# A change to a kernel

A Trainium2 kernel in raw Bass. Each change is traced through the code before it is run; then its result is given, and at the end why.

## The inputs

From the reference program:

~~~python
D_MODEL = 1024
BATCH = 1
SEQ = 256
DEPTH = 2
N_MIXERS = 2
N_META = 16
D_FF = 2816
CONV_WIDTH = 3
HEAD_DIM = 64
V_DIM = 2 * HEAD_DIM
N_HEADS = D_MODEL // (2 * HEAD_DIM)
ROT_DIM = HEAD_DIM // 4
ROPE_THETA = 500000.0
Q_BLOCK = 128
FRONT_PAD = Q_BLOCK - N_META
N_CONV_LAYERS = (DEPTH + N_MIXERS - 1) // N_MIXERS
N_ATTN_LAYERS = DEPTH // N_MIXERS
NORM_EPS = 1e-6
SUBLN_EPS = 1e-5
NEG_INF = -1e30
HGRN_HEADS = 4
HGRN_KEY = 128
HGRN_VAL = 128
HGRN_KW = HGRN_HEADS * HGRN_KEY
HGRN_VW = HGRN_HEADS * HGRN_VAL
HGRN_CHUNK = 64
POOL_WINDOWS = (2, 4, 8, 16)
POOL_GROUP = 128
POOL_WIDTH = POOL_GROUP * len(POOL_WINDOWS)
FOX_HEADS = 16
FOX_HEAD_DIM = 64
FOX_WIDTH = FOX_HEADS * FOX_HEAD_DIM
FOX_BLOCK = 128
EVEN_IN = 2 * HGRN_KW + 2 * HGRN_VW + 2 * POOL_WIDTH
EVEN_MIX = HGRN_VW + POOL_WIDTH
ODD_IN = 4 * FOX_WIDTH + FOX_HEADS
N_EVEN = (DEPTH + 1) // 2
N_ODD = DEPTH // 2
EPS = 1e-6
_drawn_inputs = setup_inputs
def setup_inputs(seed=0):
    out = dict(first_inputs(seed))
    for name, value in second_inputs(seed + 1).items():
        if name != "x":
            out[name + "_2"] = value
    return out
def setup_inputs(seed=0):
    import zlib
    import numpy as np
    out = dict(_drawn_inputs(seed))
    spreads = {}
    factors = {'attn_subln_g': 4.893,
     'ln_ffn2': 3.231,
     'norm_g_2': 5.641,
     'ada_b_2': 5.787,
     'hgrn_lb_2': 8.0,
     'hgrn_onorm_g_2': 8.0,
     'pool_scale_2': 8.0,
     'fox_b_f_2': 4.202,
     'fox_qnorm_g_2': 8.0,
     'fox_knorm_g_2': 8.0}
    for name, (base, spread) in spreads.items():
        noise = np.random.default_rng([zlib.crc32(name.encode()), seed]).standard_normal(out[name].shape)
        drawn = base * np.exp(spread * noise) if base else spread * noise
        out[name] = __import__('jax').numpy.asarray(drawn.astype(out[name].dtype))
    for name, factor in factors.items():
        out[name] = (out[name] * factor).astype(out[name].dtype)
    return out
~~~

## The kernel

This version passes the check below. Parts that the changes do not touch are left out, as marked.

~~~python
import numpy as np
import concourse.bass as bass
from concourse import mybir
from contextlib import ExitStack
F32 = mybir.dt.float32
F32R = mybir.dt.float32r
I32 = mybir.dt.int32
BF16 = mybir.dt.bfloat16
ALU = mybir.AluOpType
ACT = mybir.ActivationFunctionType
AX = mybir.AxisListType
P = 128
D = 1024
DC = D // P
META = 16
SEQ = 256
T = META + SEQ
FF = 2816
FC = FF // P
HALF = FC // 2
W8, W11 = DC * P, HALF * P
SLOTS = 4
HEADS = 8
# ... lines 24 to 30 left out
FIRST_QUAD = {}
_q = 0
for _name, _n in STAGES:
    FIRST_QUAD[_name] = _q
# ... lines 35 to 39 left out
    at = 0
# ... lines 41 to 48 left out
    return slice(META, T) if phase in REAL else slice(0, T)
def width(phase):
    return SEQ if phase in REAL else T
# ... lines 52 to 69 left out
        self.sem, self.total, self.phases, self.now = sem, 0, {}, {}
    def phase(self, name, steps, times=1):
        self.phases[name] = (self.total, steps, times)
        self.total += len(steps) * times
    def at(self, phase, step, i=0):
        base, steps, _ = self.phases[phase]
        return base + len(steps) * i + steps.index(step) + 1
    def step(self, phase, step):
        _, steps, _ = self.phases[phase]
        k = self.now.get(phase, 0)
        assert steps[k % len(steps)] == step, (phase, step, steps[k % len(steps)])
        self.now[phase] = k + 1
        return self.sem
def build(nc, w8, w11, ada_w, params_in, consts_in, masks_in, pool_w, bands_in, fl_w, x_in, out):
    ctx = ExitStack()
    with ctx:
# ... lines 86 to 89 left out
        raw = sb("raw", [P, SLOTS, W11])
        w_hi = sb("w_hi", [P, SLOTS, W11], F32R)
        w_lo = sb("w_lo", [P, SLOTS, W11], F32R)
# ... lines 93 to 96 left out
        a_hi = sb("a_hi", [P, FC, T], F32R)
        a_lo = sb("a_lo", [P, FC, T], F32R)
# ... lines 99 to 110 left out
        def part(at, n=T):
# ... lines 112 to 115 left out
        probs = part(0, 2 * (T + P + META)).rearrange("p (c k) -> p c k", c=2)
        at1, at2, atm, head_out = part(4, SEQ), arena[:, 4 * T + SEQ:4 * T + SEQ + P], part(6, SEQ), part(7, SEQ)
        ident_b, causal_b = (arena[:, 22 * T + i * 64:22 * T + i * 64 + 64].bitcast(BF16) for i in range(2))
        KA = P + META
# ... lines 120 to 148 left out
        band0 = flat_work[:, 0:4 * (P + META)].rearrange("p (g t) -> p g t", g=4)
        band1 = flat_work[:, 4 * (P + META):4 * T].rearrange("p (g t) -> p g t", g=4)
# ... lines 151 to 170 left out
        bank = [ctx.enter_context(nc.psum_tensor(f"bank{i}", [P, 512], F32)) for i in range(8)]
        STAT, ADA = bank[4], bank[5]
        raw_in = [sem(f"raw_in{s}") for s in range(SLOTS)]
        w_hi_ready, w_lo_ready, unit_done = sem("w_hi_ready"), sem("w_lo_ready"), sem("unit_done")
# ... lines 175 to 178 left out
        act, vec, pe, pool = (Steps(sem(n)) for n in ("scalar_steps", "vector_steps", "tensor_steps", "gpsimd_steps"))
# ... lines 180 to 202 left out
        ENTER_ACT = (["hi0", "sq0", "hi1", "sq1"] + [f"{a}{c + e}" for c in (2, 4, 6) for a in ("hi", "sq") for e in (0, 1)])
        ENTER_VEC = ["t0", "h0", "t1", "lo0", "h1", "t2", "lo1", "h2", "t4", "lo2", "lo3", "h4", "t6", "lo4", "lo5", "h6",
# ... lines 205 to 219 left out
        def declare_ffn(k):
            g, d = f"gu{k}", f"dn{k}"
            if k == 0:
                act.phase("pre0", [f"hi{c}" for c in range(DC)] + [f"sq{c}" for c in range(DC)])
                vec.phase("pre0", [f"lo{c}" for c in range(DC)])
            act.phase(g + "q", ["am"])
            declare_stat(f"pre{k}")
            act.phase(g + "r", ["silu0", "silu1", "hi0", "hi1"])
            vec.phase(g + "q", ["a0", "a1", "ar", "tg0", "ur0", "tg1", "ur1", "full0", "lo0", "full1", "lo1"])
            act.phase(g, ["am", "silu0", "hi0", "silu1", "hi1"], 10)
            vec.phase(g, ["tg0", "a0", "a1", "ar", "ur0", "full0", "lo0", "tg1", "ur1", "full1", "lo1"], 10)
            act.phase(d + "a", ["am"])
            act.phase(d, ["sq0", "f0", "sq1", "f1"], 4)
# ... lines 233 to 238 left out
        def declare_out1(n, res):
            act.phase(n, ["sq0", "f0", "sq1", "f1", "sq2", "f2", "sq3", "f3"], 2)
# ... lines 241 to 251 left out
        vec.phase("cin0", [a for u in range(4) for a in [f"e{u}"] + (["u0", "w20", "w10", "w00", "full0", "lo0"] if u == 2 else [])])
        for u in range(4, 4 * QUADS["cin"]):
            c = u // 3
            vec.phase(f"cin{u}", [f"e{u}"] + ([f"u{c}", f"w2{c}", f"w1{c}", f"w0{c}", f"full{c}", f"lo{c}"] if u % 3 == 2 else []))
        act.phase("conv", [f"hi{c}" for c in CH])
# ... lines 257 to 265 left out
        pool.phase("prea", ["tr0", "tr1", "tr2"])
        UNITS = SLOTS * QUADS["ain"]
        PERIODS = range(HEADS + 3)
        def head(h):
# ... lines 270 to 279 stand in the diff
                vec.phase(f"v{p}", ["v"])
            if head(p - 1):
                vec.phase(f"max{p - 1}", ["mA0", "mB0", "mA1", "mB1", "n"])
            if head(p - 2):
                vec.phase(f"full{p - 2}", ["full"])
        for p in PERIODS:
            if head(p) and p:
                act.phase(f"q{p}", ["q"])
            if p == 1:
                act.phase("preas", ["ln", "r"])
            if head(p - 3):
                act.phase(f"hi{p - 3}", ["hi"])
            if head(p) and p:
                act.phase(f"k{p}", ["k"])
            if head(p - 2):
                act.phase(f"at{p - 2}", ["atm", "at1", "at2"])
                act.phase(f"osq{p - 2}", ["osq"])
            if head(p - 1):
                act.phase(f"vn{p - 1}", ["vn", "vm"])
            if head(p - 2):
# ... lines 300 to 305 stand in the diff
            if head(p - 1) and p > 1:
                pe.phase(f"swap{p - 1}", ["pq", "pk"])
            if head(p - 2):
                pe.phase(f"tr{p - 2}", ["tr"])
                pe.phase(f"o{p - 2}", ["o"])
            if head(p - 1):
# ... lines 312 to 317 stand in the diff
        vec.phase("mod3", ["mod"])
        vec.phase("res3", ["t0", "h0", "t1", "h1", "t2", "h2", "t4", "h4", "t6", "h6"])
        def declare_pre(n):
            act.phase(n, names([("sq", c) for c in range(DC)]) + ["ln", "r"] + names([("hi", c) for c in range(DC)]))
            pe.phase(n, names([("ss", c) for c in range(DC)]))
            vec.phase(n, ["gs"] + names(lagged("t", "lo")))
# ... lines 324 to 327 left out
        act.phase("hg2", ["sq1", "hi0", "hi1"])
# ... lines 329 to 334 left out
        for a in (0, 2):
            HG_VEC += [f"on{a}", f"full{a}", f"on{a + 1}", f"full{a + 1}", f"lo{a}", f"lo{a + 1}"]
# ... lines 337 to 356 left out
        for p in FOX_PERIODS:
# ... lines 358 to 364 left out
            if pair(p - 3):
                act.phase(f"fhi{p - 3}", ["hi"])
# ... lines 367 to 377 left out
        for p in FOX_PERIODS:
# ... lines 379 to 381 left out
            if pair(p - 3):
                vec.phase(f"flo{p - 3}", ["lo"])
# ... lines 384 to 403 left out
        vec.phase("oout", ["h0", "h1", "h2", "h3"], 2)
# ... lines 405 to 408 left out
            name, first = GAIN[phase]
            return half_g[:, first, c:c + 1] if name == "half" else par(name, first + c)
        IN_PRE = {"gu0": "pre0", "cin": "prec", "gu1": "pre1", "gu2": "pre2", "ain": "prea", "gu3": "pre3",
                  "ein": "pree", "oin": "preo"}
# ... lines 413 to 419 stand in the diff
            body(0, True, False)
            with eng.Fori(1, n - 1) as j:
                body(j, False, False)
            body(n - 1, False, True)
        block = ctx.enter_context(nc.Block())
        @block.sync
        def _(sp):
# ... lines 427 to 434 left out
            def load(stage, i):
                src, n = (w11, W11) if wide(stage) else (w8, W8)
                q = FIRST_QUAD[stage] + i
                for s in range(SLOTS):
                    if not (isinstance(i, int) and q == 0):
                        sp.wait_ge(w_lo_ready, SLOTS * q - SLOTS + s + 1)
                    sp.dma_start(raw[:, s, 0:n],
                                 src[bass.ds(unit_base(stage) + SLOTS * i + s, 1), :, :].rearrange("a p n -> (a p) n")
                                 ).then_inc(raw_in[s], 16)
# ... lines 444 to 467 left out
            sp.wait_ge(vec.sem, vec.at("oout", "h3", 0))
            sp.dma_start(out[:, 0:4, :], h[:, 0:4, META:T]).then_inc(out_done, 16)
            for s in range(SLOTS):
                sp.wait_ge(vec.sem, vec.at("oout", f"h{s}", 1))
                sp.dma_start(out[:, 4 + s, :], h[:, 4 + s, META:T]).then_inc(out_done, 16)
# ... lines 473 to 485 stand in the diff
                    if nxt:
                        split_hi(nxt, 0, s)
                else:
                    split_hi(stage, i + 1, s)
# ... lines 490 to 504 left out
            def upper(phase, c):
                ts, n = toks(phase), width(phase)
                sc.activation(x_hi[:, c, 0:n], h[:, c, ts], ACT.Copy, scale=gain(phase, c)).then_inc(act.step(phase, f"hi{c}"), 1)
# ... lines 508 to 510 left out
            def enter(phase, stage):
                for step in ENTER_ACT:
                    c = int(step[2:])
                    if step[:2] == "hi":
# ... lines 515 to 518 left out
                    if step == "sq3":
                        split_hi(stage, 0, 3)
                for s in range(SLOTS):
                    if stage == "ain" and s == 3:
                        sc.wait_ge(unit_done, SLOTS * FIRST_QUAD["ain"] + 2)
                        sc.activation(q_raw[0], bank[4][:, 0:T], ACT.Copy).then_inc(act.step("first", "q"), 1)
                        sc.activation(k_raw[0], bank[6][:, 0:T], ACT.Copy).then_inc(act.step("first", "k"), 1)
                    split_hi(stage, 1, s)
# ... lines 527 to 529 left out
            def pre(phase, ready):
# ... lines 531 to 536 left out
                for c in range(DC):
                    sc.wait_ge(vec.sem, vec.at(phase, f"t{c}"))
                    sc.activation(x_hi[:, c, 0:n], xt[:, c % 2, 0:n], ACT.Identity, bias=mod[:, l, 0, c:c + 1]
                                  ).then_inc(act.step(phase, f"hi{c}"), 1)
            def ada(phase, i):
                sc.wait_ge(ada_in, 16 * i + 16)
                for c in range(DC):
                    last = sc.activation(ada_raw[:, c, :], ada_raw[:, c, :], ACT.Copy, scale=cond[:, c:c + 1])
                last.then_inc(act.step(phase, "am"), 1)
            def ffn(k):
# ... lines 547 to 554 left out
                def upper_a(phase, p, i):
                    sc.wait_ge(vec.sem, gu_step(vec, g, f"full{p}", i))
                    sc.activation(a_hi[:, bass.ds(2 * i + p, 1), 0:n].rearrange("p a t -> p (a t)"), u_t[:, p, 0:n], ACT.Copy
                                  ).then_inc(act.step(phase, f"hi{p}"), 1)
# ... lines 559 to 562 left out
                def gu_quad(i):
                    ada(g, 12 * k + i)
                    for p in range(2):
                        split_next(g, i, 2 * p)
                        silu(g, p, i)
                        split_next(g, i, 2 * p + 1)
# ... lines 569 to 576 left out
                def dn_quad(i):
                    q = FIRST_QUAD[d] + i
                    for p in range(2):
                        o = 2 * i + p
                        split_next(d, i, 2 * p)
# ... lines 582 to 585 left out
                        sc.activation(f[:, bass.ds(o, 1), 0:n].rearrange("p a t -> p (a t)"), bank[2 * p][:, 0:n],
                                      ACT.Copy, scale=half_g[:, first, bass.ds(o, 1)]).then_inc(act.step(d, f"f{p}"), 1)
                        if not (isinstance(i, int) and i == 3 and p == 1):
                            split_next(d, i, 2 * p + 1)
                quads(d, dn_quad)
                res_norm(f"res{k}")
            def evacuate(stage, n, t0=0):
                def quad(i):
                    q = FIRST_QUAD[stage] + i
                    for s in range(SLOTS):
                        sc.wait_ge(unit_done, SLOTS * q + s + 1)
                        sc.activation(arena[:, bass.ds((SLOTS * i + s) * n, n)], bank[s][:, t0:t0 + n], ACT.Copy
                                      ).then_inc(act.step(stage, f"e{s}"), 1)
                        split_next(stage, i, s)
                quads(stage, quad)
            def out1(stage, res):
                n = width(stage)
                for i in range(2):
                    q = FIRST_QUAD[stage] + i
                    for s in range(SLOTS):
                        o = SLOTS * i + s
                        sc.wait_ge(unit_done, SLOTS * q + s + 1)
                        if o >= 2:
# ... lines 609 to 615 stand in the diff
                def quad(i):
                    for s in range(SLOTS):
                        split_next(stage, i, s)
                quad(1)
# ... lines 620 to 634 left out
            for s in range(SLOTS):
                split_hi("gu0", 0, s)
                square("pre0", 2 * s)
                square("pre0", 2 * s + 1)
            for s in range(SLOTS):
                split_hi("gu0", 1, s)
# ... lines 641 to 643 left out
            def conv_upper(c):
                sc.wait_ge(vec.sem, vec.at("cin0" if c == 0 else f"cin{3 * c + 2}", f"full{c}"))
                sc.activation(a_hi[:, c, :], arena[:, (3 * c + 1) * T:(3 * c + 2) * T], ACT.Copy).then_inc(act.step("conv", f"hi{c}"), 1)
            conv_upper(0)
            for u in range(4, SLOTS * QUADS["cin"]):
                split_next("cin", u // SLOTS, u % SLOTS)
# ... lines 650 to 657 left out
            def att_done(u):
                sc.wait_ge(unit_done, SLOTS * FIRST_QUAD["ain"] + u + 1)
            def att_split(u):
                if u >= SLOTS:
                    split_next("ain", u // SLOTS, u % SLOTS)
            def raw_q(h):
                att_done(3 * h)
                sc.activation(q_raw[h % 2], (bank[3] if h == 1 else bank[3 * h % 2])[:, 0:T], ACT.Copy
                              ).then_inc(act.step(f"q{h}", "q"), 1)
            def raw_k(h):
                att_done(3 * h + 1)
                sc.activation(k_raw[h % 2], bank[(3 * h + 1) % 2][:, 0:T], ACT.Copy).then_inc(act.step(f"k{h}", "k"), 1)
            def attn_t(h):
                sc.wait_ge(pe.sem, pe.at(f"tr{h}", "tr"))
                sc.activation(atm[0:META, :], bank[7][0:META, 0:SEQ], ACT.Copy).then_inc(act.step(f"at{h}", "atm"), 1)
                sc.activation(at1, bank[7][:, SEQ:2 * SEQ], ACT.Copy).then_inc(act.step(f"at{h}", "at1"), 1)
                sc.activation(at2, bank[3][:, 0:P], ACT.Copy).then_inc(act.step(f"at{h}", "at2"), 1)
# ... lines 675 to 677 left out
            def values(h):
                sc.wait_ge(pe.sem, pe.at(f"s{h}", "vt"))
                sc.activation(vn[:, 0:2, :].rearrange("p a v -> p (a v)"), bank[5][:, 0:2 * P], ACT.Copy
                              ).then_inc(act.step(f"vn{h}", "vn"), 1)
                sc.activation(vn[0:META, 2, :], bank[5][0:META, 2 * P:3 * P], ACT.Copy).then_inc(act.step(f"vn{h}", "vm"), 1)
# ... lines 683 to 694 left out
            def upper_out(h):
                sc.wait_ge(vec.sem, vec.at(f"full{h}", "full"))
                sc.activation(a_hi[:, h, META:T], head_out, ACT.Copy).then_inc(act.step(f"hi{h}", "hi"), 1)
            for p in PERIODS:
                u = 3 * p
                if head(p) and p:
                    raw_q(p)
                    att_split(u)
                if p == 1:
                    token_norm("prea", bank[4])
                if head(p - 3):
                    upper_out(p - 3)
                if head(p) and p:
                    raw_k(p)
                    att_split(u + 1)
                if head(p - 2):
                    attn_t(p - 2)
                if head(p):
                    att_split(u + 2)
                if head(p - 2):
                    out_square(p - 2)
                if head(p - 1):
                    values(p - 1)
                if head(p - 2):
# ... lines 719 to 724 stand in the diff
            split_hi("ein", 0, 3)
            pre("pree", lambda c: vec.at("res3", h_step(c)))
            sc.preload_act_table(ACT.Sigmoid)
            def hg_done(v):
                sc.wait_ge(unit_done, SLOTS * FIRST_QUAD["ein"] + v + 1)
            def hg_split(v):
                split_next("ein", v // SLOTS - 1, v % SLOTS)
            def hg_evict(v):
                hg_done(v)
                func = ACT.Sigmoid if v < 4 else ACT.Copy if v < 8 else ACT.Silu
# ... lines 735 to 747 left out
            sc.activation(xt[:, :, 0:256], bank[5][:, :].rearrange("p (a b) -> p a b", a=2), ACT.Copy
                          ).then_inc(act.step("hg", "s2"), 1)
            def hg_tokens(name, j, at, src, v):
                hg_done(v)
                sc.activation(arena[:, (at + 2 * j) * SEQ:(at + 2 * j + 2) * SEQ], src[:, :], ACT.Copy
                              ).then_inc(act.step("hg", f"{name}{j}"), 1)
            def hg_pooled(j):
                sc.wait_ge(pe.sem, pe.at("hg", f"po{j}"))
                sc.activation(pool_a[:, 2 * j:2 * j + 2, :].rearrange("p a b -> p (a b)"), bank[2 + j][:, :], ACT.Copy
                              ).then_inc(act.step("hg", f"po{j}"), 1)
            def hg_upper(phase, c):
                sc.wait_ge(vec.sem, vec.at("hg", f"full{c}"))
                sc.activation(a_hi[:, c, 0:SEQ], hg[4 + c % 4], ACT.Copy).then_inc(act.step(phase, f"hi{c}"), 1)
# ... lines 761 to 794 left out
            def out2(stage):
                for i in range(2):
                    for s in range(SLOTS):
                        split_next(stage, i, s)
            out2("eout")
            pre("preo", lambda c: vec.at("eout", f"h{c % 4}", c // 4))
            sc.activation(flw_hi[:, :, :], flw[:, :, :], ACT.Copy).then_inc(act.step("fl0", "whi"), 1)
            def lower_half(u):
                sc.wait_ge(unit_done, SLOTS * FIRST_QUAD["oin"] + u + 1)
                sc.activation(fox_unit(u), fox_bank(u)[:, SEQ:2 * SEQ], ACT.Copy).then_inc(act.step(f"c{u}", "c"), 1)
# ... lines 805 to 811 left out
            def fox_probs_t(j):
                for e in range(2):
                    sc.wait_ge(pe.sem, pe.at(f"ft{j}", f"t{e}"))
                    sc.activation(probs_t[:, e, :], bank[(7, 3)[e]][:, 0:3 * P], ACT.Copy).then_inc(act.step(f"ft{j}", f"t{e}"), 1)
            def fox_values(j):
# ... lines 817 to 819 left out
                sc.activation(vn[:, 0:2, :].rearrange("p a v -> p (a v)"), bank[2][:, 0:2 * P], ACT.Copy
# ... lines 821 to 829 left out
            def fox_upper(j):
                sc.wait_ge(vec.sem, vec.at(f"ff{j}", "full"))
                sc.activation(a_hi[:, j, 0:SEQ], xt[:, 1, 0:SEQ], ACT.Copy).then_inc(act.step(f"fhi{j}", "hi"), 1)
            def fox_split_hi(u):
                split_next("oin", u // SLOTS, u % SLOTS)
# ... lines 835 to 865 left out
                    fox_split_hi(u + 2)
                if pair(p - 1):
                    fox_values(p - 1)
                    fox_exps(p - 1)
# ... lines 870 to 880 stand in the diff
                    nxt = stage_after(stage)
                    if nxt:
                        split_lo(nxt, 0, s)
                else:
                    split_lo(stage, i + 1, s)
# ... lines 886 to 893 left out
            def pre(phase):
# ... lines 895 to 900 left out
                for what, c in lagged("t", "lo"):
                    if what == "t":
                        if c >= 2:
                            own(phase, f"lo{c - 2}")
                        ve.scalar_tensor_tensor(xt[:, c % 2, 0:n], h[:, c, ts], gs[:, l, c:c + 1], r_t[:, 0:n], ALU.mult, ALU.mult
                                                ).then_inc(vec.step(phase, f"t{c}"), 1)
                    else:
                        ve.wait_ge(act.sem, act.at(phase, f"hi{c}"))
                        ve.scalar_tensor_tensor(x_lo[:, c, 0:n], xt[:, c % 2, 0:n], mod[:, l, 0, c:c + 1],
                                                x_hi[:, c, 0:n].bitcast(F32), ALU.add, ALU.subtract
                                                ).then_inc(vec.step(phase, f"lo{c}"), 1)
# ... lines 912 to 920 left out
            def lower(phase, c):
                ts, n = toks(phase), width(phase)
                ve.wait_ge(act.sem, act.at(phase, f"hi{c}"))
                ve.scalar_tensor_tensor(x_lo[:, c, 0:n], h[:, c, ts], gain(phase, c), x_hi[:, c, 0:n].bitcast(F32),
                                        ALU.mult, ALU.subtract).then_inc(vec.step(phase, f"lo{c}"), 1)
            def enter(res, phase, stage):
                ts, n = toks(phase), width(phase)
                ve.wait_ge(act.sem, act.at(res, "r"))
                for step in ENTER_VEC:
# ... lines 930 to 932 left out
                    elif step[0] == "h":
# ... lines 934 to 936 left out
                split_lo(stage, 0, 3)
# ... lines 938 to 942 left out
            def ffn(k):
# ... lines 944 to 964 left out
                def lower_a(phase, p, i):
                    at = bass.ds(2 * i + p, 1)
                    ve.wait_ge(act.sem, gu_step(act, g, f"hi{p}", i))
                    ve.tensor_tensor(a_lo[:, at, 0:n].rearrange("p a t -> p (a t)"), u_t[:, p, 0:n],
                                     a_hi[:, at, 0:n].rearrange("p a t -> p (a t)").bitcast(F32), ALU.subtract
                                     ).then_inc(vec.step(phase, f"lo{p}"), 1)
                for s in range(SLOTS):
                    split_lo(g, 1, s)
                ada(g + "q", 0, 0, act.at(g + "q", "am"))
                ve.wait_ge(act.sem, act.at(f"pre{k}s", "r"))
                ve.wait_ge(unit_done, SLOTS * FIRST_QUAD[g] + SLOTS)
# ... lines 976 to 982 left out
                def gu_quad(i):
                    q = FIRST_QUAD[g] + i
                    for p in range(2):
                        ve.wait_ge(unit_done, SLOTS * q + 2 * p + 1)
                        gate(g, p, bank[2 * p])
                        split_next(g, i, 2 * p)
# ... lines 989 to 991 left out
                        ve.wait_ge(vec.sem, gu_step(vec, g, f"lo{p}", i - 1))
                        up(g, p, bank[2 * p + 1])
                        full(g, p, i)
                        split_next(g, i, 2 * p + 1)
# ... lines 996 to 1000 left out
                def dn_quad(i):
                    for s in range(SLOTS):
                        if not (isinstance(i, int) and i == 3 and s == 3):
                            split_next(d, i, s)
# ... lines 1005 to 1007 left out
            def add_halves(stage):
                def quad(i):
                    q = FIRST_QUAD[stage] + i
                    for s in range(SLOTS):
                        part = arena[:, bass.ds((SLOTS * i + s) * SEQ, SEQ)]
                        ve.wait_ge(act.sem, act.at(stage, f"e{s}", i))
                        ve.tensor_tensor(part, part, bank[s][:, 0:SEQ], ALU.add).then_inc(vec.step(stage, f"d{s}"), 1)
                        split_next(stage, i, s)
# ... lines 1016 to 1022 stand in the diff
                             ).then_inc(vec.step("setup", "lam"), 1)
            for k, (name, first) in enumerate([("ln_ffn1", 8), ("ln_ffn2", 8), ("ln_ffn1", 24), ("ln_ffn2", 24)]):
                ve.tensor_scalar(half_g[:, k, :], par(name, first, 8), 0.5, None, ALU.mult
# ... lines 1026 to 1033 left out
            ve.tensor_tensor(lb3[:, 0, :], row[0], lbm[:, :], ALU.subtract).then_inc(vec.step("setup", "lb1"), 1)
            ve.tensor_tensor(lb3[:, 1:3, :], prm[:, PARAMS["hgrn_lb"][0] + 4:PARAMS["hgrn_lb"][0] + 12].rearrange("p (r c) -> p r c", r=2),
                             lbm[:, :].unsqueeze(1).broadcast_to([P, 2, 4]), ALU.subtract).then_inc(vec.step("setup", "lb2"), 1)
# ... lines 1037 to 1047 left out
            ve.tensor_tensor(neg_lam[:, :], lam_exp[:, 1:2], lam_exp[:, 0:1], ALU.subtract).then_inc(vec.step("setup", "lamd"), 1)
# ... lines 1049 to 1052 left out
            for s in range(SLOTS):
                split_lo("gu0", 0, s)
# ... lines 1055 to 1071 left out
            def conv_lower(phase, c):
                ve.wait_ge(act.sem, act.at("conv", f"hi{c}"))
                ve.tensor_tensor(a_lo[:, c, :], arena[:, (3 * c + 1) * T:(3 * c + 2) * T], a_hi[:, c, :].bitcast(F32),
                                 ALU.subtract).then_inc(vec.step(phase, f"lo{c}"), 1)
            for s in range(SLOTS):
                split_lo("cin", 1, s)
            ve.wait_ge(act.sem, act.at("precs", "r"))
            ve.wait_ge(unit_done, SLOTS * FIRST_QUAD["cin"] + SLOTS)
# ... lines 1080 to 1084 left out
            for u in range(SLOTS, SLOTS * QUADS["cin"]):
                ve.wait_ge(unit_done, SLOTS * FIRST_QUAD["cin"] + u + 1)
# ... lines 1087 to 1089 left out
                split_next("cin", u // SLOTS, u % SLOTS)
# ... lines 1091 to 1100 left out
            for s in range(SLOTS):
                split_lo("ain", 1, s)
# ... lines 1103 to 1109 left out
            def att_split(u):
                if u >= SLOTS:
                    split_next("ain", u // SLOTS, u % SLOTS)
            def rope(h):
                b = h % 2
                qr, qx = q_raw[b][:, META:T], q_x[:, 0:SEQ]
                ve.wait_ge(act.sem, act.at(*((f"k{h}", "k") if h else ("first", "k"))))
                ve.tensor_tensor(q_rot[b][:, 0:SEQ], qr, cos_r[:, META:T], ALU.mult).then_inc(vec.step(f"rope{h}", "qc"), 1)
                ve.tensor_tensor(k_rot[b], k_raw[b], cos_r, ALU.mult).then_inc(vec.step(f"rope{h}", "kc"), 1)
                ve.wait_ge(pe.sem, pe.at(f"swap{h}", "pk"))
                ve.tensor_tensor(qx, bank[5][:, 0:SEQ], sin_r[:, META:T], ALU.mult).then_inc(vec.step(f"rope{h}", "qx"), 1)
# ... lines 1121 to 1125 left out
            def value(h):
                ve.wait_ge(unit_done, SLOTS * FIRST_QUAD["ain"] + 3 * h + 3)
# ... lines 1128 to 1138 left out
            def softmax(h):
                r = small[:, 24:28]
                ve.wait_ge(act.sem, act.at(f"e{h}", "eB1"))
                ve.reciprocal(r, small[:, 16:20]).then_inc(vec.step(f"soft{h}", "r"), 1)
                own(f"soft{h}", "r")
                ve.tensor_scalar(r[:, 2:4], r[:, 2:4], neg_lam[:, :], None, ALU.mult).then_inc(vec.step(f"soft{h}", "l"), 1)
                own(f"soft{h}", "l")
                for b, (at, n) in enumerate(((0, KA), (KA, T))):
                    e0, e1 = probs[:, 0, at:at + n], probs[:, 1, at:at + n]
                    ve.tensor_scalar(e1, e1, r[:, 2 + b:3 + b], None, ALU.mult).then_inc(vec.step(f"soft{h}", "bA" if b == 0 else "bB"), 1)
                    own(f"soft{h}", "bA" if b == 0 else "bB")
                    ve.scalar_tensor_tensor(e0, e0, r[:, b:b + 1], e1, ALU.mult, ALU.add
                                            ).then_inc(vec.step(f"soft{h}", "aA" if b == 0 else "aB"), 1)
            def full_out(h):
                ve.wait_ge(act.sem, act.at(f"on{h}", "r"))
                if h:
                    own(f"lo{h - 1}", "lo")
                ve.scalar_tensor_tensor(head_out, bank[3][:, P:P + SEQ], sub_g[:, :], r_t[:, 0:SEQ], ALU.mult, ALU.mult
                                        ).then_inc(vec.step(f"full{h}", "full"), 1)
            def lower_out(h):
# ... lines 1159 to 1172 stand in the diff
                    att_split(u + 1)
                    value(p)
                    att_split(u + 2)
                if head(p - 1):
                    maxima(p - 1)
                if head(p - 2):
# ... lines 1179 to 1181 left out
            evac_out1("aout")
# ... lines 1183 to 1186 left out
            for c in (0, 1, 2, 4, 6):
                normed("res3", c, SEQ)
                added("res3", c, slice(META, T), SEQ)
            split_lo("ein", 0, 3)
# ... lines 1191 to 1194 left out
            def hg_split(v):
                split_next("ein", v // SLOTS - 1, v % SLOTS)
# ... lines 1197 to 1268 left out
            def hg_out(a):
                ve.wait_ge(act.sem, act.at(f"hn{a // 2}", "r"))
                e = (a % 2) * SEQ
                own("hg", f"lo{4 + a}")
# ... lines 1273 to 1276 left out
            def hg_lower(phase, c):
                ve.wait_ge(act.sem, act.at(phase, f"hi{c}"))
                ve.tensor_tensor(a_lo[:, c, 0:SEQ], hg[4 + c % 4], a_hi[:, c, 0:SEQ].bitcast(F32), ALU.subtract
                                 ).then_inc(vec.step("hg", f"lo{c}"), 1)
# ... lines 1281 to 1300 left out
            def out2(stage, l):
                for i in range(2):
                    q = FIRST_QUAD[stage] + i
                    for s in range(SLOTS):
                        split_next(stage, i, s)
                        c = SLOTS * i + s
                        ve.wait_ge(unit_done, SLOTS * q + s + 1)
                        ve.scalar_tensor_tensor(h[:, c, META:T], out1_bank(stage, i, s)[:, 0:SEQ], mod[:, l, 2, c:c + 1],
                                                h[:, c, META:T], ALU.mult, ALU.add).then_inc(vec.step(stage, f"h{s}"), 1)
# ... lines 1310 to 1312 left out
            ve.tensor_tensor(flw_lo[:, :, :], flw[:, :, :], flw_hi[:, :, :].bitcast(F32), ALU.subtract).then_inc(vec.step("fl0", "wlo"), 1)
# ... lines 1314 to 1318 left out
            def fox_split_lo(u):
                split_next("oin", u // SLOTS, u % SLOTS)
            z, nz, az = (pool_a[0:16, i, :] for i in range(3))
            ls, cum, ncum = (pool_b[0:16, i, :] for i in (1, 0, 3))
            for u in range(GATES):
# ... lines 1324 to 1332 left out
                if u == 4:
                    ve.wait_ge(act.sem, act.at("fl", "ln"))
                    ve.scalar_tensor_tensor(ls, z, 0.0, pool_b[0:16, 0, :], ALU.min, ALU.subtract).then_inc(vec.step("cum", "logf"), 1)
# ... lines 1336 to 1377 left out
            def fox_lower(j):
                ve.wait_ge(act.sem, act.at(f"fhi{j}", "hi"))
                ve.tensor_tensor(a_lo[:, j, 0:SEQ], xt[:, 1, 0:SEQ], a_hi[:, j, 0:SEQ].bitcast(F32), ALU.subtract
                                 ).then_inc(vec.step(f"flo{j}", "lo"), 1)
# ... lines 1382 to 1468 left out
        def _(te):
            def product(dst, s, w, rhs_hi, rhs_lo, first, last):
                a = w * P
                te.matmul(dst, w_hi[:, s, a:a + P], rhs_hi, start=first, stop=False)
                te.matmul(dst, w_hi[:, s, a:a + P], rhs_lo, start=False, stop=False)
                return te.matmul(dst, w_lo[:, s, a:a + P], rhs_hi, start=False, stop=last)
# ... lines 1475 to 1518 left out
            def first_quad(phase, stage, n, dsts=(bank[4], bank[6], bank[7])):
                q = FIRST_QUAD[stage]
                te.wait_ge(w_lo_ready, SLOTS * q + 3)
                def lower(k):
                    te.wait_ge(vec.sem, vec.at(phase, f"lo{k}"))
# ... lines 1524 to 1527 left out
                for k in range(DC):
                    te.wait_ge(act.sem, act.at(phase, f"hi{k}"))
                    for s in range(3):
                        te.matmul(dsts[s][:, 0:n], w_hi[:, s, k * P:(k + 1) * P], x_hi[:, k, 0:n], start=k == 0, stop=False)
                        te.matmul(dsts[s][:, 0:n], w_lo[:, s, k * P:(k + 1) * P], x_hi[:, k, 0:n], start=False, stop=False)
# ... lines 1533 to 1537 left out
            def second_quad(phase, stage, n, free):
                q = FIRST_QUAD[stage] + 1
# ... lines 1540 to 1549 left out
            def later_quads(stage, n, free):
                def quad(i):
                    q = FIRST_QUAD[stage] + i
# ... lines 1553 to 1565 left out
            def lo_ready(phase):
                return lambda k: (vec.sem, vec.at(phase, f"lo{k}"))
            def ada(k, units):
                for i in units:
# ... lines 1570 to 1579 left out
            def ffn(k):
# ... lines 1581 to 1585 left out
                def dn_quad(i):
                    q = FIRST_QUAD[d] + i
                    for s in range(SLOTS):
                        te.wait_ge(w_lo_ready, SLOTS * q + s + 1)
                        p = s // 2
                        if isinstance(i, int) and i == 0:
                            if s == 0:
                                te.wait_ge(vec.sem, vec.at(g, "lo0", 9))
                            if s == 1:
                                te.wait_ge(vec.sem, vec.at(g, "lo1", 9))
                        elif s % 2 == 0:
# ... lines 1597 to 1599 left out
                        for kk in range(HALF):
                            kc = HALF * (s % 2) + kk
                            last = product(bank[2 * p][:, 0:n], s, kk, a_hi[:, kc, 0:n], a_lo[:, kc, 0:n],
# ... lines 1603 to 1614 left out
            def out1(stage, res_, ready=None, k_ready=None):
                project(stage, width(stage), a_hi, a_lo, lambda s, i: (act.sem, act.at(stage, f"f{s}", i)),
# ... lines 1617 to 1623 left out
            for s, dst in enumerate((bank[4], bank[6], bank[7], bank[3])):
                te.wait_ge(w_lo_ready, s + 1)
                for k in range(DC):
                    if s == 0:
                        te.wait_ge(vec.sem, vec.at("pre0", f"lo{k}"))
                    last = product(dst[:, 0:T], s, k, x_hi[:, k, 0:T], x_lo[:, k, 0:T], k == 0, k == DC - 1)
# ... lines 1630 to 1635 left out
            for u in range(8, SLOTS * QUADS["cin"]):
                te.wait_ge(w_lo_ready, SLOTS * FIRST_QUAD["cin"] + u + 1)
                te.wait_ge(*cin_free(u - 4))
                unit("cin", bank[u % SLOTS], u % SLOTS, T)
            out1("cout", "resc", k_ready=lambda k: (vec.sem, vec.at("cin0" if k == 0 else f"cin{3 * k + 2}", f"lo{k}")))
# ... lines 1641 to 1645 left out
            def ain_unit(u):
                te.wait_ge(w_lo_ready, SLOTS * FIRST_QUAD["ain"] + u + 1)
# ... lines 1648 to 1654 left out
            def swapped(h):
# ... lines 1656 to 1660 left out
                te.matmul(bank[5][:, 0:SEQ], con("ropeswap"), q_raw[h % 2][:, META:T], start=True, stop=True
# ... lines 1662 to 1664 left out
            def scores(h):
# ... lines 1666 to 1677 left out
                te.transpose(bank[5][:, 0:P], v_t[b][:, META:KA], ident)
                te.transpose(bank[5][:, P:2 * P], v_t[b][:, KA:T], ident)
                te.transpose(bank[5][0:META, 2 * P:3 * P], v_t[b][:, 0:META], ident).then_inc(pe.step(f"s{h}", "vt"), 1)
            def attn_t(h):
                te.wait_ge(vec.sem, vec.at(f"soft{h}", "aB"))
                if h:
                    te.wait_ge(vec.sem, vec.at(f"full{h - 1}", "full"))
                a, b = probs[:, 0, 0:KA], probs[:, 0, KA:KA + T]
                te.transpose(bank[7][0:META, 0:P], a[:, 0:META], ident)
                te.transpose(bank[7][0:META, P:SEQ], b[:, 0:META], ident)
                te.transpose(bank[7][:, SEQ:SEQ + P], a[:, META:KA], ident)
                te.transpose(bank[7][:, SEQ + P:2 * SEQ], b[:, META:KA], ident)
                te.transpose(bank[3][:, 0:P], b[:, KA:T], ident).then_inc(pe.step(f"tr{h}", "tr"), 1)
            def head_sum(h):
                te.wait_ge(act.sem, act.at(f"at{h}", "at2"))
                te.wait_ge(act.sem, act.at(f"vn{h}", "vm"))
                dst = bank[3][:, P:P + SEQ]
                te.matmul(dst, vn[0:META, 2, :], atm[0:META, :], start=True, stop=False)
                te.matmul(dst, vn[:, 0, :], at1, start=False, stop=False)
                te.matmul(dst[:, P:SEQ], vn[:, 1, :], at2, start=False, stop=True).then_inc(pe.step(f"o{h}", "o"), 1)
# ... lines 1698 to 1704 stand in the diff
                    te.wait_ge(vec.sem, vec.at(f"lo{k}", "lo"))
                    for s in units:
                        last = product(out1_bank("aout", 0, s)[:, 0:SEQ], s, k, a_hi[:, k, META:T], a_lo[:, k, META:T],
# ... lines 1708 to 1713 stand in the diff
            te.wait_ge(pool.sem, pool.at("prea", "tr2"))
            te.matmul(bank[4][:, 0:T], ones[:, :], sq8[:, 0, :], start=True, stop=True).then_inc(pe.step("prea", "ss"), 1)
            ain_unit(5)
            scores(0)
            for p in range(2, HEADS):
# ... lines 1719 to 1721 left out
                attn_t(p - 2)
# ... lines 1723 to 1726 left out
            last = HEADS - 1
            swapped(last)
            te.wait_ge(vec.sem, vec.at(f"v{last}", "v"))
            aout_part((0, 1), range(0, 5))
            attn_t(last - 1)
            te.wait_ge(vec.sem, vec.at(f"rope{last}", "kx"))
            aout_part((2,), range(0, 5))
            head_sum(last - 1)
# ... lines 1735 to 1754 stand in the diff
                    last.then_inc(unit_done, 1)
                res_last("resa", act.at("aout", "sq3", 1))
            aout_last()
            first_quad("pre3", "gu3", SEQ)
# ... lines 1759 to 1761 left out
            def hg_unit(v):
                te.wait_ge(w_lo_ready, SLOTS * FIRST_QUAD["ein"] + v + 1)
# ... lines 1764 to 1766 left out
            def hg_tokens(dst, v, blk):
                te.wait_ge(w_lo_ready, SLOTS * FIRST_QUAD["ein"] + v + 2)
# ... lines 1769 to 1771 left out
                for k in range(DC):
                    ks = slice(k * P, (k + 1) * P)
                    te.matmul(out_, x_hi[:, k, ts], w_hi[:, s:s + 2, ks], start=k == 0, stop=False)
                    te.matmul(out_, x_lo[:, k, ts], w_hi[:, s:s + 2, ks], start=False, stop=False)
                    last = te.matmul(out_, x_hi[:, k, ts], w_lo[:, s:s + 2, ks], start=False, stop=k == DC - 1)
# ... lines 1777 to 1791 left out
            def hg_pooled(j):
                te.wait_ge(act.sem, act.at("hg", f"eu{j}"))
                for e in range(2):
                    g = 2 * j + e
                    dst = bank[2 + j][:, e * SEQ:(e + 1) * SEQ]
                    u0, u1 = (hg[16 + 2 * j + blk][:, e * P:(e + 1) * P] for blk in range(2))
                    te.matmul(dst[:, 0:P + META], u0, band0[:, g, :], start=True, stop=False)
                    te.matmul(dst[:, P:P + META], u1, band1[:, g, 0:META], start=False, stop=True)
                    last = te.matmul(dst[:, P + META:SEQ], u1, band1[:, g, META:P], start=True, stop=True)
# ... lines 1801 to 1824 left out
            def eout_part(units, chunks):
                for s in units:
                    te.wait_ge(w_lo_ready, SLOTS * FIRST_QUAD["eout"] + s + 1)
                for k in chunks:
                    te.wait_ge(vec.sem, vec.at("hg", f"lo{k}"))
                    for s in units:
                        last = product(out1_bank("eout", 0, s)[:, 0:SEQ], s, k, a_hi[:, k, 0:SEQ], a_lo[:, k, 0:SEQ],
# ... lines 1832 to 1871 left out
            for s in range(SLOTS):
                te.wait_ge(w_lo_ready, SLOTS * FIRST_QUAD["eout"] + SLOTS + s + 1)
                if s == 3:
                    te.wait_ge(vec.sem, vec.at("eout", "h0", 0))
                for k in range(DC):
                    last = product(out1_bank("eout", 1, s)[:, 0:SEQ], s, k, a_hi[:, k, 0:SEQ], a_lo[:, k, 0:SEQ], k == 0, k == DC - 1)
                last.then_inc(unit_done, 1)
            pre("preo")
            def fox_project(u):
                te.wait_ge(w_lo_ready, SLOTS * FIRST_QUAD["oin"] + u + 1)
# ... lines 1882 to 1886 left out
            def fox_first():
                te.wait_ge(w_lo_ready, SLOTS * FIRST_QUAD["oin"] + 3)
                for k in range(DC):
                    te.wait_ge(vec.sem, vec.at("preo", f"lo{k}"))
# ... lines 1891 to 1932 left out
            def oout_part(units, pairs):
                for s in units:
                    te.wait_ge(w_lo_ready, SLOTS * FIRST_QUAD["oout"] + s + 1)
                for k in pairs:
                    te.wait_ge(vec.sem, vec.at(f"flo{k}", "lo"))
# ... lines 1938 to 1978 left out
            for s in range(SLOTS):
                te.wait_ge(w_lo_ready, SLOTS * FIRST_QUAD["oout"] + SLOTS + s + 1)
                if s == 3:
                    te.wait_ge(vec.sem, vec.at("oout", "h0", 0))
# ... lines 1983 to 2090 left out
~~~

## The check

Each version is built for the chip and then run in the instruction-level simulator with its race detector on. The run must end, and the outputs must be finite and agree with the reference within bounds. A version can fail by a data race, a semaphore race, a deadlock, NaN or inf, wrong values, a read of memory that it has not written, or a refusal by the build. The simulator fills memory that was never written with NaN and refuses most reads of bytes that still belong to an earlier tile.

## Change 1, to the kernel above

~~~diff
--- before.py
+++ after.py
@@ -270,10 +270,12 @@
             return 0 <= h < HEADS
         vec.phase("att", ["ib", "cb", "cr", "sr"])
         for p in PERIODS:
+            if head(p - 2):
+                vec.phase(f"soft{p - 2}", ["r", "l", "bA", "aA", "bB", "aB"])
+            if p == HEADS + 1:
+                vec.phase("early", ["lo0", "lo1"])
             if head(p - 3):
                 vec.phase(f"lo{p - 3}", ["lo"])
-            if head(p - 2):
-                vec.phase(f"soft{p - 2}", ["r", "l", "bA", "aA", "bB", "aB"])
             if head(p - 1):
                 vec.phase(f"rope{p - 1}", ["qc", "kc", "qx", "kx", "qs", "ks"])
             if head(p):
@@ -300,6 +302,8 @@
                 act.phase(f"on{p - 2}", ["ln", "r"])
             if head(p - 1):
                 act.phase(f"e{p - 1}", ["eA0", "eB0", "eA1", "eB1"])
+            if p == HEADS:
+                act.phase("early", ["hi0", "hi1"])
         pe.phase("swap0", ["pq", "pk"])
         pe.phase("prea", ["ss"])
         for p in PERIODS:
@@ -312,6 +316,8 @@
                 pe.phase(f"s{p - 1}", ["s0", "s1", "vt"])
             if head(p - 2):
                 pe.phase(f"oss{p - 2}", ["oss"])
+            if p == HEADS:
+                pe.phase("early", ["u0", "u1"])
         declare_out1("aout", "resa")
         declare_enter("pre3")
         declare_ffn(3)
@@ -413,7 +419,9 @@
         def out1_bank(stage, i, s):
             if stage == "eout":
                 return bank[((6, 7, 0, 1), (2, 3, 5, 6))[i][s]]
-            if stage in ("aout", "oout"):
+            if stage == "aout":
+                return bank[((0, 1, 2, 5), (4, 6, 3, 7))[i][s]]
+            if stage == "oout":
                 return bank[((0, 1, 2, 5), (3, 6, 7, 0))[i][s]]
             return bank[s]
         def one_behind(eng, n, body):
@@ -473,13 +481,13 @@
             sp.wait_ge(out_done, 16 * 5)
         @block.scalar
         def _(sc):
-            def split_hi(stage, i, s):
+            def split_hi(stage, i, s, a=0):
                 n = W11 if wide(stage) else W8
                 q = FIRST_QUAD[stage] + i
                 sc.wait_ge(raw_in[s], 16 * q + 16)
                 if not (isinstance(i, int) and q == 0):
                     sc.wait_ge(unit_done, SLOTS * q - SLOTS + s + 1)
-                sc.activation(w_hi[:, s, 0:n], raw[:, s, 0:n], ACT.Copy).then_inc(w_hi_ready, 1)
+                sc.activation(w_hi[:, s, a:n], raw[:, s, a:n], ACT.Copy).then_inc(w_hi_ready, 1)
             def split_next(stage, i, s):
                 if isinstance(i, int) and i == QUADS[stage] - 1:
                     nxt = stage_after(stage)
@@ -609,7 +617,9 @@
                             sc.wait_ge(pool.sem, pool.at(stage, f"add{o - 2}"))
                         sc.activation(sq[:, o % 2, 0:n], out1_bank(stage, i, s)[:, 0:n], ACT.Square).then_inc(act.step(stage, f"sq{s}"), 1)
                         sc.activation(f[:, o, 0:n], out1_bank(stage, i, s)[:, 0:n], ACT.Copy, scale=gain(res, o)).then_inc(act.step(stage, f"f{s}"), 1)
-                        if o < 7:
+                        if stage == "aout" and o < 2:
+                            split_hi(stage, 1, s, 7 * P)
+                        elif o < 7:
                             split_next(stage, i, s)
                 res_norm(res)
             def split_quads(stage, after=None):
@@ -719,6 +729,11 @@
                     out_norm(p - 2)
                 if head(p - 1):
                     exps(p - 1)
+                if p == HEADS:
+                    for s in range(2):
+                        sc.wait_ge(raw_in[s], 16 * (FIRST_QUAD["aout"] + 1) + 16)
+                        sc.wait_ge(pe.sem, pe.at("early", f"u{s}"))
+                        sc.activation(w_hi[:, s, 0:7 * P], raw[:, s, 0:7 * P], ACT.Copy).then_inc(act.step("early", f"hi{s}"), 1)
             out1("aout", "resa")
             enter("pre3", "gu3")
             ffn(3)
@@ -870,11 +885,11 @@
             out2("oout")
         @block.vector
         def _(ve):
-            def split_lo(stage, i, s):
+            def split_lo(stage, i, s, a=0):
                 n = W11 if wide(stage) else W8
                 q = FIRST_QUAD[stage] + i
                 ve.wait_ge(w_hi_ready, SLOTS * q + s + 1)
-                ve.tensor_tensor(w_lo[:, s, 0:n], raw[:, s, 0:n], w_hi[:, s, 0:n].bitcast(F32), ALU.subtract
+                ve.tensor_tensor(w_lo[:, s, a:n], raw[:, s, a:n], w_hi[:, s, a:n].bitcast(F32), ALU.subtract
                                  ).then_inc(w_lo_ready, 1)
             def split_next(stage, i, s):
                 if isinstance(i, int) and i == QUADS[stage] - 1:
@@ -1016,7 +1031,10 @@
                 quads(stage, quad)
             def evac_out1(stage):
                 for o in range(7):
-                    split_next(stage, o // SLOTS, o % SLOTS)
+                    if stage == "aout" and o < 2:
+                        split_lo(stage, 1, o, 7 * P)
+                    else:
+                        split_next(stage, o // SLOTS, o % SLOTS)
             ve.wait_ge(params_in_, 16)
             lam = PARAMS["lam"][0]
             ve.tensor_tensor(lam_pair[:, :], prm[:, lam:lam + 3:2], prm[:, lam + 1:lam + 4:2], ALU.mult
@@ -1159,14 +1177,22 @@
                 ve.wait_ge(act.sem, act.at(f"hi{h}", "hi"))
                 ve.tensor_tensor(a_lo[:, h, META:T], head_out, a_hi[:, h, META:T].bitcast(F32), ALU.subtract
                                  ).then_inc(vec.step(f"lo{h}", "lo"), 1)
+            EARLY = 7 * P
+            def early_lo(s):
+                ve.wait_ge(act.sem, act.at("early", f"hi{s}"))
+                ve.tensor_tensor(w_lo[:, s, 0:EARLY], raw[:, s, 0:EARLY], w_hi[:, s, 0:EARLY].bitcast(F32), ALU.subtract
+                                 ).then_inc(vec.step("early", f"lo{s}"), 1)
             for p in PERIODS:
                 u = 3 * p
+                if head(p - 2):
+                    softmax(p - 2)
+                if p == HEADS + 1:
+                    early_lo(0)
+                    early_lo(1)
                 if head(p):
                     att_split(u)
                 if head(p - 3):
                     lower_out(p - 3)
-                if head(p - 2):
-                    softmax(p - 2)
                 if head(p - 1):
                     rope(p - 1)
                 if head(p):
@@ -1698,7 +1724,12 @@
             def square_sum(h):
                 te.wait_ge(act.sem, act.at(f"osq{h}", "osq"))
                 te.matmul(bank[7][:, 0:SEQ], ones[:, :], sq[:, 0, 0:SEQ], start=True, stop=True).then_inc(pe.step(f"oss{h}", "oss"), 1)
-            def aout_part(units, heads):
+            def early_part(s, heads):
+                te.wait_ge(vec.sem, vec.at("early", f"lo{s}"))
+                te.wait_ge(act.sem, act.at(f"e{HEADS - 1}", "eB1"))
+                for k in heads:
+                    product(out1_bank("aout", 1, s)[:, 0:SEQ], s, k, a_hi[:, k, META:T], a_lo[:, k, META:T], k == 0, False)
+            def aout_part(units, heads, step=None):
                 for s in units:
                     te.wait_ge(w_lo_ready, SLOTS * FIRST_QUAD["aout"] + s + 1)
                 for k in heads:
@@ -1708,6 +1739,8 @@
                                        k == 0, k == DC - 1)
                         if k == DC - 1:
                             last.then_inc(unit_done, 1)
+                        if step and k == DC - 2:
+                            last.then_inc(pe.step(step, f"u{s}"), 1)
             te.wait_ge(tables_in, 80)
             swapped(0)
             ain_unit(4)
@@ -1735,20 +1768,23 @@
             scores(last)
             square_sum(last - 1)
             te.wait_ge(act.sem, act.at(f"vn{last}", "vm"))
-            aout_part((3,), range(0, 6))
-            aout_part((0, 1, 2), range(5, 6))
-            aout_part((0, 1, 2, 3), range(6, 7))
+            aout_part((3,), range(0, 5))
+            aout_part((0, 1), range(5, 7), "early")
+            aout_part((2, 3), range(5, 7))
             attn_t(last)
+            early_part(0, range(0, 3))
             head_sum(last)
+            early_part(0, range(3, 5))
             square_sum(last)
+            early_part(0, range(5, 7))
+            early_part(1, range(0, 7))
             aout_part((0, 1, 2, 3), range(7, 8))
             def aout_last():
                 for s in range(SLOTS):
                     te.wait_ge(w_lo_ready, SLOTS * FIRST_QUAD["aout"] + SLOTS + s + 1)
-                    if s == 3:
-                        te.wait_ge(act.sem, act.at("aout", "f0", 0))
-                    for k in range(DC):
+                    for k in range(DC) if s >= 2 else (7,):
                         if s == 3 and k == 5:
+                            te.wait_ge(act.sem, act.at("aout", "f0", 1))
                             res_most("resa", pool.at("aout", "add6"))
                         last = product(out1_bank("aout", 1, s)[:, 0:SEQ], s, k, a_hi[:, k, META:T], a_lo[:, k, META:T],
                                        k == 0, k == DC - 1)
~~~

### Trace

1. Hunks in order.
 - Vector declarations: `soft{p-2}` moves ahead of `lo{p-3}`; phase `early` (`lo0`, `lo1`) is added at p == 9.
 - Scalar declarations: `early` (`hi0`, `hi1`) at p == 8, after `e7`.
 - Tensor declarations: `early` (`u0`, `u1`) at p == 8, after `oss6`.
 - `out1_bank`: aout's second quad uses banks 4, 6, 3, 7; oout keeps its own table.
 - `split_hi` gains a start column `a`.
 - `out1`: for aout with o < 2, only columns 7*P onward of slots 0 and 1 are split, and `w_hi_ready` is incremented there.
 - Scalar head loop at p == 8: columns 0:7P of `w_hi` slots 0 and 1 are written after `raw_in` and `early u{s}`.
 - `split_lo` and `evac_out1`: the same column split on the vector side.
 - Vector head loop: `softmax` first, then `early_lo(0)` and `early_lo(1)` at p == 9.
 - Tensor: `early_part` added; `aout_part` gains a `step`; the order of aout parts changes; `aout_last` does only chunk 7 for s < 2, and its `f0` wait moves.

2. Declaration order against issue order. `Steps.at` uses declared positions, so each engine must issue in that order.
 - Vector at p = 9: declared `soft7`, `early`, `lo6`. Issued `softmax(7)`, `early_lo(0)`, `early_lo(1)`, `lower_out(6)`.
 - Scalar at p = 8: declared `e7`, then `early`. Issued `exps(7)`, then the two activations.
 - Tensor: `scores(7)`, `square_sum(6)`, then the `early` parts, as declared.
 All three agree, so the step numbers carry their intended meaning.

3. Moving `softmax(p-2)` ahead of `att_split(u)` and `lower_out(p-3)`: does it wait on something that now needs a later vector instruction? It waits `act.at(f"e{h}", "eB1")`. For p = 2 that is `e0`, the last scalar work of period 1, which depends on the vector's period-1 maxima. At a middle trip, p = 5, `e3` belongs to scalar period 4, also behind vector work already issued.
 Does it overwrite what `lower_out` reads? `probs` spans 2*(272+128+16) = 832 columns from the arena's start, while `head_out = part(7, SEQ)` starts at 7T if parts are T wide, as the neighbour `arena[:, 4 * T + SEQ:...]` for part 4 suggests. These do not meet. The move itself closes on the printed lines.

4. Loading the second aout quad early. The sync engine reloads raw slot s after `sp.wait_ge(w_lo_ready, SLOTS * q - SLOTS + s + 1)`. With q = aout + 1, that is completion of the first aout quad's `w_lo` in slot s. The last ain units, 20 to 23, split those slots; units 21 to 23 are in period 7. So the raw data can arrive before the scalar's p == 8 work, and `raw_in` does not hold it back.

5. The new wait on the tensor engine. At p == 8 the scalar engine issues `sc.wait_ge(pe.sem, pe.at("early", f"u{s}"))` before it overwrites columns 0:7P of `w_hi`. This protects chunks 0 to 6 of the first aout quad, read by `product`. Who increments `u0`? The call `aout_part((0, 1), range(5, 7), "early")`, under `if step and k == DC - 2`. DC = 1024/128 = 8, so DC - 2 = 6: the increment is on the last matmul of head 6 for slot 0.
 By hand: k = 5 waits `lo5`, then products for s = 0 and s = 1, with no increment. k = 6 first does `te.wait_ge(vec.sem, vec.at(f"lo{k}", "lo"))`, which is `lo6`; only then come the s = 0 product with `u0` and the s = 1 product with `u1`. Thus `u0` cannot occur before vector step `lo6`.

6. When does `lo6` run? `lower_out(p - 3)` gives h = 6 at p = 9. In that same trip the vector engine first issues `early_lo(0)`, whose first line is `ve.wait_ge(act.sem, act.at("early", f"hi{s}"))`. The Trainium skill's PSUM page states that the VectorE and ScalarE queues are strict FIFO, so `lower_out(6)` cannot pass the waiting instruction.
 Does scalar `early hi0` occur independently? No: its activation waits on `u0` by the line in step 5. The chain is:
 - tensor `u0` waits for vector `lo6`;
 - vector `lo6` is behind `early_lo(0)`;
 - `early_lo(0)` waits for scalar `early hi0`;
 - scalar `early hi0` waits for tensor `u0`.
 This closes a cycle with no free edge.

7. Could the vector counter reach the `lo6` threshold another way? `vec.at` returns base + index + 1 on a single counter, and `early lo0` and `early lo1` are declared before `lo6`. The threshold therefore includes both early steps. Increments come from vector instructions in their issued order, and the next possible one after `soft7` is `early lo0`. The counter stops there, at least three short of the threshold.

8. A second, independent cycle through the scalar engine. `lower_out(6)` also waits `act.at("hi6", "hi")`. The scalar engine issues `upper_out(p - 3)` for head 6 at p = 9, while the new activations are at the end of p = 8. So scalar `hi6` sits behind `early hi0`, which waits `u0`, which needs `lo6`, which needs `hi6`. Even without the vector's new order, this ring holds.

9. Is the block reached? The tensor engine must get to head 6 of the early part. The prior parts use heads 0 to 4, and `lo4` is in vector period 7. `lo5` is in vector period 8, with `hi5` in scalar period 8 before the new wait. `aout_part((3,), ...)` needs aout slot 3's `w_lo`, split by unit 23 in period 7. Vector period 8 then has `full6`, whose `on6` is in scalar period 8 before `exps(7)`. Nothing added earlier stops these, so all three engines arrive at the ring.

10. Remaining places, briefly.
 - Column split: 0:7P early and 7P:8P later cover all of W8 = 8P, and `aout_last` for s < 2 multiplies only chunk 7, after `early_part` covered 0 to 6 with `k == 0` starting the group.
 - Banks 4 and 6 in `early_part`: the wait on `e7 eB1` places it after the last exponentials.
 - `aout_last`: bank 4 is out1's fifth output, and the `res_most` call now waits `f0` of quad 1, the evacuation of that bank; the body of `res_most` is left out.
 - Operand types match those of the existing splits, sliced at multiples of 128 columns.
 These lie at or behind the blocked point and show no earlier refusal.

11. Weighing. The semaphore ring of steps 5 to 8 holds on every schedule, because each edge is either a printed wait or in-order issue on one engine. No race or wrong value in the printed lines precedes it. The forecast is a deadlock: the tensor engine waiting on `lo6`, the scalar engine on `early u0`, and the vector engine on `early hi0`.

Verdict before the run: it deadlocks (chance of passing: 3 in 100).

### Result

The version deadlocked.

~~~text
DeadlockException: Deadlock detected!
simulate(): machine quiescent with 22 timeline(s) still parked — deadlock:
  core 0 I-10797: parked on SemWait { wait: SyncWait { sync_type: semaphore, id: 117, ant_name: Some("vector_steps"), wait_mode: sem_ge_imm, wait_value: Some(709), wait_reg: None }, receive_overhead_ns: 29 }
  core 0 I-2455: parked on SemWait { wait: SyncWait { sync_type: semaphore, id: 118, ant_name: Some("tensor_steps"), wait_mode: sem_ge_imm, wait_value: Some(75), wait_reg: None }, receive_overhead_ns: 8 }
  core 0 I-5026: parked on SemWait { wait: SyncWait { sync_type: semaphore, id: 116, ant_name: Some("scalar_steps"), wait_mode: sem_ge_imm, wait_value: Some(454), wait_reg: None }, receive_overhead_ns: 7 }
[cut]
~~~

## Trying a fix

Steps 5 to 8 of the trace found this. In the message, the `vector_steps` wait for 709 is likely the tensor engine's `lo6`, the `tensor_steps` wait for 75 the scalar engine's `u0`, and the `scalar_steps` wait for 454 the vector engine's `early hi0`. The list is cut.

~~~diff
--- before.py
+++ after.py
@@ -273,8 +273,8 @@
             if head(p - 2):
                 vec.phase(f"soft{p - 2}", ["r", "l", "bA", "aA", "bB", "aB"])
+            if head(p - 3):
+                vec.phase(f"lo{p - 3}", ["lo"])
             if p == HEADS + 1:
                 vec.phase("early", ["lo0", "lo1"])
-            if head(p - 3):
-                vec.phase(f"lo{p - 3}", ["lo"])
             if head(p - 1):
                 vec.phase(f"rope{p - 1}", ["qc", "kc", "qx", "kx", "qs", "ks"])
@@ -292,4 +292,6 @@
             if head(p - 3):
                 act.phase(f"hi{p - 3}", ["hi"])
+            if p == HEADS + 1:
+                act.phase("early", ["hi0", "hi1"])
             if head(p) and p:
                 act.phase(f"k{p}", ["k"])
@@ -303,6 +305,4 @@
             if head(p - 1):
                 act.phase(f"e{p - 1}", ["eA0", "eB0", "eA1", "eB1"])
-            if p == HEADS:
-                act.phase("early", ["hi0", "hi1"])
         pe.phase("swap0", ["pq", "pk"])
         pe.phase("prea", ["ss"])
@@ -715,4 +715,9 @@
                 if head(p - 3):
                     upper_out(p - 3)
+                if p == HEADS + 1:
+                    for s in range(2):
+                        sc.wait_ge(raw_in[s], 16 * (FIRST_QUAD["aout"] + 1) + 16)
+                        sc.wait_ge(pe.sem, pe.at("early", f"u{s}"))
+                        sc.activation(w_hi[:, s, 0:7 * P], raw[:, s, 0:7 * P], ACT.Copy).then_inc(act.step("early", f"hi{s}"), 1)
                 if head(p) and p:
                     raw_k(p)
@@ -730,9 +735,4 @@
                 if head(p - 1):
                     exps(p - 1)
-                if p == HEADS:
-                    for s in range(2):
-                        sc.wait_ge(raw_in[s], 16 * (FIRST_QUAD["aout"] + 1) + 16)
-                        sc.wait_ge(pe.sem, pe.at("early", f"u{s}"))
-                        sc.activation(w_hi[:, s, 0:7 * P], raw[:, s, 0:7 * P], ACT.Copy).then_inc(act.step("early", f"hi{s}"), 1)
             out1("aout", "resa")
             enter("pre3", "gu3")
@@ -1187,11 +1187,11 @@
                 if head(p - 2):
                     softmax(p - 2)
-                if p == HEADS + 1:
-                    early_lo(0)
-                    early_lo(1)
                 if head(p):
                     att_split(u)
                 if head(p - 3):
                     lower_out(p - 3)
+                if p == HEADS + 1:
+                    early_lo(0)
+                    early_lo(1)
                 if head(p - 1):
                     rope(p - 1)
~~~

Scalar `hi6` and vector `lo6` now come before the early splits, on both engines and in both declarations, so `u0` and `u1` can arrive. The early splits still precede scalar `attn_t(7)` and vector `full7`, which do not feed `u0` or `u1`. The remaining risk is a hidden fault around banks 4, 6, 3 and 7 in `aout_last`, `res_most` or a left-out user of those banks; it weighs moderately against passing. Chance of passing: 77 in 100.

The patched version passed the check.

The pass confirms that moving the early splits behind `upper_out(6)` and `lower_out(6)` removes the deadlock, and no second fault showed; the patched version was not run on a chip. The patch cures the fault: `u0` still needs `lo6`, but nothing that waits for `u0` stands before it now. It gives up no start that could have happened: the early splits wait for `u0`, which needs `lo6`, so they could never run ahead of head 6's splits. The moves were tested only together.

## Why change 1 failed

The rule comes from the code plus the Trainium skill's strict FIFO for the ScalarE and VectorE queues: a wait placed on an in-order engine must not need anything that the same engine issues after it, directly or through another engine.

Before the change, `split_next` in `out1` and `evac_out1` refilled these slots after the head loop. By then both engines had issued their work for every head, so the `unit_done` wait before a refill could be met.

A chip would be harmed: the same waits cannot be met, and the skill's hang page names unsatisfiable semaphore waits as a cause of hangs (not run).

The trace in hindsight. The cause reached is the real one. Steps 5, 6 and 8 decided it and hold. The second ring of step 8 means that reordering the vector engine alone would not have been enough, and the patched version moves the work on both engines. The recounted numbers hold: 832 columns for `probs`, DC - 2 = 6, units 21 to 23 in period 7, and three vector steps from `soft7` to `lo6`. Step 3 leaned on a left-out body of `part`. Step 10's remarks on banks 4 and 6 and on `res_most` rest partly on left-out lines. The deadlock left them untested in the failing version; the patched version keeps that bank table and those waits, and passed the check with them.

To carry over. When a weight buffer's reload is moved earlier on in-order engines, follow the semaphore that frees it back to its last producer, and check that this producer's own inputs are not queued behind the reload on the same engines.
